# A change to a kernel

A Trainium2 kernel in raw Bass. Each change is traced through the code before it is run; then its result is given, and at the end why.

## The inputs

From the reference program:

~~~python
D_MODEL = 1024
BATCH = 1
SEQ = 256
DEPTH = 2
GRID_W = 64
CTX_LEN = 256
N_MIXERS = 3
N_MOD = 9
D_FF = 2816
MACARON_W = 0.5
NORM_EPS = 1e-6
NEG_INF = -1e9
DA_HEADS = 8
DA_HEAD_DIM = 64
DA_Q_BLOCK = 128
ROPE_BASE = 10000.0
ROPE_PAIRS = DA_HEAD_DIM // 4
NA_HEADS = 16
NA_HEAD_DIM = D_MODEL // NA_HEADS
NA_ROWS = 8
NA_COLS = 16
RW_HEAD = 64
RW_HEADS = D_MODEL // RW_HEAD
RW_DECAY_LORA = 64
RW_AAA_LORA = 64
RW_GATE_LORA = 160
RW_LN_EPS = 64e-5
HEAD_DIM = 64
N_EVEN = (DEPTH + 1) // 2
N_ODD = DEPTH // 2
D_FF_2 = ((8 * D_MODEL // 3 + 255) // 256) * 256
POOL_WINDOWS = (2, 4, 8, 16)
POOL_GROUPS = len(POOL_WINDOWS)
POOL_WIDTH = D_MODEL // 4
POOL_GC = POOL_WIDTH // POOL_GROUPS
ATTN_Q_HEADS = (3 * D_MODEL // 4) // HEAD_DIM
ATTN_KV_HEADS = ATTN_Q_HEADS // 3
GQA_GROUP = ATTN_Q_HEADS // ATTN_KV_HEADS
WINDOW = 128
ATTN_BLOCK = 128
ROPE_THETA = 10000.0
EVEN_IN = POOL_WIDTH + (ATTN_Q_HEADS + 2 * ATTN_KV_HEADS) * HEAD_DIM
CONV_CH = D_MODEL // 2
def setup_inputs(seed=0):
    out = dict(first_inputs(seed))
    for name, value in second_inputs(seed + 1).items():
        if name != "x":
            out[name + "_2"] = value
    return out
def setup_inputs(seed=0):
    import zlib
    import numpy as np
    out = dict(_drawn_inputs(seed))
    spreads = {}
    factors = {'na_rpb': 4.749,
     'ev_sink_2': 8.0,
     'cv_dw_b_2': 7.066,
     'cv_ln_g_2': 4.908,
     'cv_ln_b_2': 28.35,
     'ssm_conv_b_2': 3.985,
     'ssm_D_2': 6.189,
     'ssm_norm_w_2': 5.143}
    for name, (base, spread) in spreads.items():
        noise = np.random.default_rng([zlib.crc32(name.encode()), seed]).standard_normal(out[name].shape)
        drawn = base * np.exp(spread * noise) if base else spread * noise
        out[name] = jnp.asarray(drawn.astype(out[name].dtype))
    for name, factor in factors.items():
        out[name] = (out[name] * factor).astype(out[name].dtype)
    return out
~~~

## The kernel

This version passes the check below. Parts that the changes do not touch are left out, as marked.

~~~python
from contextlib import ExitStack
import numpy as np
import concourse.bass as bass
from concourse import mybir
F32 = mybir.dt.float32
F32R = mybir.dt.float32r
BF16 = mybir.dt.bfloat16
ACT = mybir.ActivationFunctionType
ALU = mybir.AluOpType
AX_X = mybir.AxisListType.X
P = 128
D = 1024
KT = D // P
SEQ = 256
BOTH = 2 * SEQ
DFF = 2816
FT = DFF // P
NF = FT // 2
EPS = 1e-6
HD = 64
CHUNK = 2 * P
COLS = KT * CHUNK
N_MOD = 9
GRID_W = 64
NA_H, NA_WIN = 16, 16
EV_QH = 12
CONV_K = 31
SSM_H, SSM_G = 16, 4
XBC = 2048
NEG = -1e9
FAR = -1e30
RING = 3
LEAD = 2
ADA_RING = 3
HOLD = 2, 3
EV_HEADS = [0, 3, 1, 4, 2, 5, 6, 9, 7, 10, 8, 11]
def param_columns():
    sizes = [("gain", 12 * KT), ("ada_b", 2 * N_MOD * KT),
             ("lam", 4 * HD), ("subln", 1), ("sink", EV_QH), ("pool_scale", 2), ("dw_w", 4 * CONV_K),
             ("dw_b", 4), ("ln_g", 4), ("ln_b", 4), ("cw", 16 * 4), ("cb", 16), ("a_log", 2 * SSM_H),
             ("dt_bias", 2 * SSM_H), ("skip", KT), ("ssm_norm", KT)]
    at, out = 0, {}
    for name, n in sizes:
        out[name] = (at, n)
        at += n
    return out, at
FIRST_PAIRS = [(1, 0), (1, 2), (0, 0), (0, 2), (1, 4), (1, 6), (0, 4), (0, 6)]
FIRST_CTX = [[14, 15, 0], [5, 1, 6], [7, 2, 8], [3, 9, 4], [10, 11, 12], [13]]
PASSES = [(0, 0), (0, 1), (1, 0), (1, 1), (2, 0), (2, 1), (3, 0), (3, 1)] + [(s, 0) for s in range(4, 12)]
PRES = [(s, c) for s in range(5) for c in range(2)] + [(s, 0) for s in range(5, 12)]
FFNS = [0, 2, 3, 5, 6, 8, 9, 11]
def ffn_of(s):
    return s // 3 * 2 + (s % 3 == 2)
def weight_plan():
    plan = []
    def ffn(s, c):
        plan.append((f"in{s}{'xc'[c]}", "w_ffn_in", ffn_of(s) * 2 * NF, 2 * NF, COLS))
        plan.append((f"out{s}{'xc'[c]}", "w_ffn_out", ffn_of(s) * NF, NF, COLS))
    ffn(0, 0)
    ffn(0, 1)
    plan.append(("v1x", "w_mix", 8, 4, COLS))
    plan.append(("qk1", "w_mix", 0, 8, COLS))
    plan.append(("v1c", "w_mix", 8, 4, COLS))
    plan.append(("out1x", "w_mix_out", 0, 4, COLS))
    plan.append(("out1c", "w_mix_out", 0, 4, COLS))
    for s in (2, 3):
        ffn(s, 0)
        ffn(s, 1)
    plan.append(("v4x", "w_mix", 20, 4, COLS))
    plan.append(("k4", "w_mix", 16, 4, COLS))
    plan.append(("v4c", "w_mix", 20, 4, COLS))
    plan.append(("q4", "w_mix", 12, 4, COLS))
    plan.append(("out4x", "w_mix_out", 4, 4, COLS))
    ffn(5, 0)
    ffn(6, 0)
    plan.append(("in7", "w_mix", 24, 6, COLS))
    plan.append(("out7x", "w_mix_out", 8, 4, COLS))
    ffn(8, 0)
    ffn(9, 0)
    plan.append(("in10", "w_mix", 30, 4, COLS))
    plan.append(("dt10", "w_dt", 0, 1, KT * 2 * SSM_H))
    plan.append(("in10b", "w_mix", 34, 12, COLS))
    plan.append(("out10x", "w_mix_out", 12, 6, COLS))
    ffn(11, 0)
    return plan
def ada_units(layer, m, conds):
    return [(layer, m, kt, conds) for kt in range(KT)]
def ada_plan(first):
    tiles, units = [], []
    for m in (2, 3, 4, 5, 6, 7):
# ... lines 91 to 97 stand in the diff
    for m in range(5):
        units += [[u] for u in ada_units(1, m, (0, 1))]
    for m in (5, 6, 7, 8):
        only_x = ada_units(1, m, (0,))
        units += [only_x[2 * n:2 * n + 2] for n in range(4)]
    spots = []
    for s in (2, 3):
        for c in "xc":
            spots += [first[f"in{s}{c}"] + 2 * f for f in range(NF)] + [first[f"out{s}{c}"] + j for j in range(NF)]
    tiles += [(g, *u) for g, us in zip(spots[1:], units) for u in us]
    return tiles
def build_program(nc, t, out):
    plan = weight_plan()
    slot_cols, first, count_of, source = [], {}, {}, []
    for name, src, row, n, cols in plan:
        first[name], count_of[name] = len(slot_cols), n
        slot_cols += [cols] * n
        order = [0, 2, 4, 1, 3, 5] + list(range(6, n)) if name == "in0x" else range(n)
        source += [(src, row + j) for j in order]
    n_slots = len(slot_cols)
    columns, n_columns = param_columns()
    ada = ada_plan(first)
    ada_done, ada_at = {}, {}
    for n, (g, layer, m, kt, conds) in enumerate(ada):
        ada_at.setdefault(g, []).append(n)
        ada_done[layer, m, conds] = n + 1
    first_after_da = next(n for n, a in enumerate(ada) if a[0] > first["in2x"])
    with ExitStack() as ctx:
        top = [(nc.sbuf_base + 31) // 32 * 32]
        def place(name, shape, dt, offset=None):
            item = 2 if dt == BF16 else 4
            size = (int(np.prod(shape[1:])) * item + 31) // 32 * 32
            where = top[0] if offset is None else offset
            if offset is None:
                top[0] += size
            assert where + size <= nc.sbuf_usable_end, (name, where + size, nc.sbuf_usable_end)
            return nc.alloc_sbuf_tensor_at(name, shape, dt, offset=where)
        def sem(name):
            return ctx.enter_context(nc.semaphore(name))
        raw = place("w_raw", [P, RING, COLS], F32)
        whi = place("w_high", [P, RING, COLS], F32R)
        wlo = place("w_rest", [P, RING, COLS], F32R)
        h = place("residual", [P, 4, D], F32)
        u_at = top[0]
        u = place("u_parts", [P, 2, 2, KT, SEQ], F32R)
        mix_at = top[0]
        mix_end = mix_at + 80384
        top[0] = mix_end
        post_gain = place("post_gain_row", [P, D], F32)
        t1 = place("post_term", [P, D], F32)
        xn = place("normed", [P, D], F32)
        v_cols = xn[:].rearrange("p (k q) -> p k q", q=P)
        junk = place("squares_unread", [P, D], BF16)
        par = place("params", [P, n_columns], F32)
        A = place("pre_scale", [P, 6, 2, KT], F32)
        B = place("pre_shift", [P, 6, 2, KT], F32)
        G = place("post_scale", [P, 6, 2, KT], F32)
        mod_sum = place("mod_sum", [P, 2 * N_MOD, 2, KT], F32)
        ones = place("ones", [P, P], F32)
        ident = place("identity", [P, P], F32)
        small = place("small", [P, 16], F32)
        table_out = place("table_out", [P, 40], F32)
        post_col = place("post_columns", [P, 5, 2 * len(PASSES)], F32)
        pre_col = place("pre_columns", [P, 5, 2 * len(PRES)], F32)
        ghi = place("gated_high", [P, FT, SEQ], F32R, offset=mix_at)
        glo = place("gated_rest", [P, FT, SEQ], F32R, offset=mix_at + 22528)
        fa = place("silu_out", [P, 2, 2, SEQ], F32, offset=mix_at + 45056)
        cond = place("cond_rows", [P, 2, D], F32, offset=mix_at + 49152)
        ada_w = place("ada_tiles", [P, ADA_RING, D], F32, offset=mix_at + 57344)
        gt = place("gated", [P, 2, 2, SEQ], F32, offset=mix_at + 69632)
        first_tiles = [place(f"ada_first{n}", [P, 2, D], F32, offset=mix_at + 8192 * n) for n in range(5)]
        first_tiles += [place(f"ada_first{5 + n}", [P, 2, D], F32, offset=u_at + 2 * KT * SEQ * 4 + 8192 * n)
                        for n in range(2)]
        first_tiles += [ada_w[:, 0:2]]
        first_terms = place("first_terms", [P, D], F32, offset=mix_at + 45056)
        ada_terms = place("ada_terms", [P, D], F32, offset=mix_at + 73728)
        pre_gain = place("pre_gain_row", [P, D], F32, offset=mix_at + 76288)
        lead_at = [mix_at + 49152, u_at + 2 * KT * SEQ * 4]
        lead_hi = [place(f"w_high_lead{n}", [P, COLS], F32R, offset=lead_at[n]) for n in range(2)]
        lead_lo = [place(f"w_rest_lead{n}", [P, COLS], F32R, offset=lead_at[n] + 4 * COLS) for n in range(2)]
# ... lines 178 to 185 left out
        pairs = [ctx.enter_context(nc.psum_tensor(f"banks{2 * n}{2 * n + 1}", [P, 2, 512], F32)) for n in range(4)]
        bank = [pairs[n // 2][:, n % 2] for n in range(8)]
# ... lines 188 to 244 left out
        begins = {s: first[f"in{s}x" if s in FFNS else f"in{s}"] for s in range(5, 12)}
        lead_of = {begins[s] + n: n for s in begins for n in range(2)}
        in_ring = [g for g in range(n_slots) if g not in lead_of]
        ring_pos = {g: q for q, g in enumerate(in_ring)}
# ... lines 249 to 265 left out
        def make_high(g):
            act = nc.scalar
            act.wait_ge(raw_landed[g % RING], 16 * (g // RING + 1))
            if g in lead_of:
                name = next(m for m, _, _, n, _ in plan if m.startswith("out") and first[m] + n == g - lead_of[g])
                act.wait_ge(w_used, first[name])
            elif ring_pos[g] >= RING:
# ... lines 273 to 284 left out
        def split_upto(s, c, j):
            name = f"out{s}{'xc'[c]}"
            n, g = count_of[name], first[name] + j + LEAD
            if s >= 4:
                g = min(g + (j >= n - 3), first[name] + n + 1)
# ... lines 290 to 311 left out
        def sum_first(tile, c, n):
# ... lines 313 to 319 left out
            elif n >= 2:
# ... lines 321 to 333 left out
        def sums_of_ctx(f):
            done = 2 * len(FIRST_PAIRS) + sum(len(tiles) for tiles in FIRST_CTX[:f])
            for i, tile in enumerate(FIRST_CTX[f]):
# ... lines 337 to 340 left out
        def load_ada(sp, n):
# ... lines 342 to 344 left out
            elif n:
# ... lines 346 to 348 left out
        def sum_ada(n):
# ... lines 350 to 355 left out
            for i, c in enumerate(conds):
# ... lines 357 to 380 left out
        def await_pre_mod(eng, s, c):
            layer, m = s // 3, 3 * (s % 3)
            eng.wait_ge(pre_mod_ready, 1 + max(n for n, (l, k, cs) in enumerate(pre_mods)
# ... lines 384 to 408 left out
        def y_pair(s, c, tt):
            return pairs[{(1, 0): [0, 1], (1, 1): [3, 2], (4, 0): [0, 1], (7, 0): [0, 1], (10, 0): [3, 2]}.get((s, c), [3, 1])[tt]]
        def u_pair(s, c, tt):
            if s >= 5:
                return pairs[[3, 2][tt]]
            return pairs[[3, 2][tt]] if (s, c) in ((0, 0), (1, 1), (4, 1)) else pairs[0]
        def await_y(eng, s, c, tt):
            if tt == 0:
                eng.wait_ge(y_first_done, PASSES.index((s, c)) + 1)
            else:
                name = f"out{s}{'xc'[c]}"
                eng.wait_ge(w_used, first[name] + count_of[name])
# ... lines 421 to 620 left out
        def slot_in(s, c, f, half):
            g = first[f"in{s}{'xc'[c]}"]
# ... lines 623 to 628 left out
        def ffn_in_pe(s, c):
            pe = nc.tensor
            g0, b0 = first[f"in{s}{'xc'[c]}"], gates_before(s, c)
            def half_of(f, half, tt):
# ... lines 633 to 665 left out
                elif half == 1:
# ... lines 667 to 732 left out
        def out_pe(s, c, acts_hi, acts_lo, ready=None, after=None, between=None):
            pe = nc.tensor
            name = f"out{s}{'xc'[c]}"
            g0, n = first[name], count_of[name]
            def slot(j, tt):
# ... lines 738 to 755 left out
                elif j == n - 1:
# ... lines 757 to 825 left out
        def ffn_act(s, c):
            act = nc.scalar
            g0, g1 = first[f"in{s}{'xc'[c]}"], first[f"out{s}{'xc'[c]}"]
# ... lines 829 to 870 left out
        def ffn_dve(s, c):
            g0, g1 = first[f"in{s}{'xc'[c]}"], first[f"out{s}{'xc'[c]}"]
# ... lines 873 to 939 left out
        rope_done = sem("rope_done")
# ... lines 941 to 950 left out
        total = {"taken": 0, "rope": 0, "item": 0, "copy": 0, "sum": 0, "const": 0}
# ... lines 952 to 963 left out
        attn_pt1 = place("attn_probs_turned", [P, 2, 4, P], F32, offset=turned_at + 6 * BOTH * 4)
# ... lines 965 to 967 left out
        class Projection:
            def __init__(self, s, seg, kinds, aside=None):
                self.s, self.g0, self.kinds = s, first[seg], kinds
                self.base = total["taken"]
                self.release = None
                self.n = 2 * len(kinds)
                total["taken"] += self.n
                self.aside = aside or {}
                group, self.group, self.filled = -1, [], []
                for c, kind in enumerate(kinds):
# ... lines 978 to 993 left out
            def pe_chunk(self, c, tiles=(0, 1)):
# ... lines 995 to 998 left out
                for m in tiles:
# ... lines 1000 to 1009 left out
                    elif self.free_at(c, m) is not None and not self.filled[c]:
# ... lines 1011 to 1102 left out
        class Attention:
            LEAST, SUM, INVERSE, LEAST_CTX = 0, 1, 2, 2
            def __init__(self, items, keys, sinks=None, after=None, turn=0):
                self.turn = turn
                self.items, self.keys, self.sinks, self.after = items, keys, sinks, after
                self.n0, self.s0, self.c0 = total["item"], total["sum"], total["copy"]
                self.copies = keys // SEQ
                total["item"] += len(items)
                total["copy"] += self.copies * len(items)
                if sinks:
                    total["sum"] += 2 * len(items)
# ... lines 1114 to 1116 left out
            def scores(self, i):
                return pairs[(i + self.turn) % 2]
# ... lines 1119 to 1126 left out
            def score(self, i):
                pe = nc.tensor
                it = self.items[i]
                if "ready" in it:
                    pe.wait_ge(*it["ready"])
                if i >= 2:
                    pe.wait_ge(att_exp, 2 * (self.n0 + i - 1))
                for j in range(2):
                    ins = pe.matmul(self.scores(i)[:, j, 0:self.keys], it["q"][j], it["k"][j], start=True, stop=True)
                ins.then_inc(att_scored, 1)
            def pe(self):
                pe = nc.tensor
                n = len(self.items)
                for i in range(2, n + 3):
                    if i < n:
                        self.score(i)
# ... lines 1143 to 1154 left out
                    if i >= 3:
                        t_, it = i - 3, self.items[i - 3]
# ... lines 1157 to 1167 left out
            def exponentials(self, i):
# ... lines 1169 to 1176 left out
                if self.sinks:
                    for j in range(2):
                        head = self.items[i]["head"] + j
                        act.activation(sink_e[:, 2 * i + j:2 * i + j + 1], pcol("sink", head, head + 1), ACT.Exp,
                                       bias=self.col(self.LEAST, i, j)).then_inc(att_sum, 1)
            def act(self):
                act = nc.scalar
                n = len(self.items)
                nk = self.keys // P
                for i in range(2, n + 3):
# ... lines 1187 to 1201 left out
                    if i >= 3:
                        t_, it = i - 3, self.items[i - 3]
                        act.wait_ge(att_pv, self.n0 + t_ + 1)
                        act.activation(it["out"][0], self.out_bank(t_), ACT.Copy).then_inc(att_high, 1)
            def least(self, i):
                dve = nc.vector
                it = self.items[i]
# ... lines 1209 to 1219 left out
            def dve(self):
                dve = nc.vector
                n = len(self.items)
                for i in range(1, n + 4):
# ... lines 1224 to 1237 left out
                    if i >= 4:
                        t_, it = i - 4, self.items[i - 4]
# ... lines 1240 to 1253 left out
        def shift_act(r0, t_, ps, scale):
            act = nc.scalar
            if t_ >= 4:
                act.wait_ge(rope_done, r0 + t_ - 3)
# ... lines 1258 to 1261 left out
        def rope_dve(r0, t_, m, src, cos, sin, taken):
            dve = nc.vector
            dve.wait_ge(proj_taken, taken)
            if t_:
                dve.wait_ge(rope_done, r0 + t_)
            link(dve, dve.tensor_tensor(ta[:, 0, 0:SEQ], src[:, m, 0:SEQ], cos, ALU.mult))
            link(dve, dve.tensor_tensor(ta[:, 1, 0:SEQ], shifted[:, t_ % 4], sin, ALU.mult))
            dve.tensor_tensor(src[:, m, 0:SEQ], ta[:, 0, 0:SEQ], ta[:, 1, 0:SEQ], ALU.add).then_inc(rope_done, 1)
        class DiffAttention:
            def __init__(self, s=1):
# ... lines 1272 to 1279 left out
                last = [bank[4], bank[5]]
                self.proj = Projection(s, "v1x", ["tx"] * 4 + ["fb"] * 8 + ["tc"] * 4, {14: last, 15: last})
                self.e = place("da_exp", [P, 4, BOTH], F32, offset=mix_at + 69632)
                self.r0 = total["rope"]
                total["rope"] += 16
                total["const"] += 1
                self.const = total["const"]
                items = []
                for hh in range(KT):
                    for qt in range(4):
                        k0 = 0 if qt < 2 else SEQ
                        keys = BOTH - k0
                        items.append({
                            "maps": [(self.qk[j * HD:(j + 1) * HD, hh, qt * P:(qt + 1) * P],
                                      self.qk[j * HD:(j + 1) * HD, 8 + hh, k0:BOTH]) for j in range(2)],
                            "keys": keys,
                            "v": [self.v[:, kt, hh * P:(hh + 1) * P] for kt in range(k0 // P, 4)]})
                self.items = items
                names = ["scored", "max", "exp", "probs", "turned", "copied", "pv", "taken", "mean", "root", "inverse",
                         "scaled", "o_turned", "high", "rest"]
                self.sem = {n: sem("da_" + n) for n in names}
            def loads(self, sp):
                sp.dma_start(self.rope[:], t["rope1"]).then_inc(const_landed, 16)
            def pe(self, pe):
                for c in range(14):
                    mixer_chunk_pe(self.proj, 1, c)
                pe.wait_ge(proj_taken, self.proj.base + 24)
                self.score(0)
                self.proj.pe_chunk(14)
                pe.wait_ge(proj_taken, self.proj.base + 28)
                self.score(1)
                self.proj.pe_chunk(15)
                self.attend_pe()
            def out(self, pe):
                def tokens(part, c):
                    return lambda k, tt: part[:, k, c * SEQ + tt * P:c * SEQ + (tt + 1) * P]
                def turn_last(j):
                    if j == 0:
                        for hh in range(4, KT):
                            self.turn_head(hh)
                def after(j):
                    if j == 0:
                        turn_pe(2, 0, 0)
                out_pe(1, 0, tokens(self.ohi, 0), tokens(self.olo, 0),
                       ready=lambda k, tt: pe.wait_ge(self.sem["rest"], k + 1), after=turn_last)
                out_pe(1, 1, tokens(self.ohi, 1), tokens(self.olo, 1), after=after,
                       between=lambda: turn_pe(2, 0, 1))
            def act(self, act):
                g0 = self.proj.g0
                for c in range(16):
                    if c == 0:
                        ctx_act(1, c)
                    highs(g0 + c + LEAD)
                    if c == 0:
                        post_take_root(0, 1, 1)
                    if c == 1:
                        ctx_act(1, c)
                    if c >= 14:
                        self.exponentials(c - 14)
                    act.wait_ge(w_used, g0 + c + 1)
                    for m in range(2):
                        e, ps = 2 * c + m, self.proj.bank_of(c, m)
                        if 4 <= c < 12:
                            scale = 0.125 if e < 16 else 1.0
                            act.activation(self.qk[:, e - 8], ps, ACT.Copy, scale=scale)
                            ins = shift_act(self.r0, e - 8, ps, scale)
                            ins.then_inc(proj_taken, 1)
                        elif c % 2:
                            v = self.v[:, m if c < 4 else 2 + m, c % 4 // 2 * 512:(c % 4 // 2 + 1) * 512]
                            act.activation(v, ps, ACT.Copy).then_inc(proj_taken, 2)
                    if c == 2:
                        ctx_act(1, c)
                    if c == 3:
                        attention_setup_act(act)
                self.attend_act()
                self.root(1)
                for hh in range(4, KT):
                    self.high(hh)
            def dve(self, dve):
                g0 = self.proj.g0
# ... lines 1360 to 1365 stand in the diff
                    else:
                        ctx_dve(1, c)
                    if c == 3:
                        attention_setup_dve(dve)
                    sums_at(g0 + c)
                    if c == 5:
                        dve.wait_ge(const_landed, 16 * self.const)
                    if 5 <= c <= 12:
# ... lines 1374 to 1381 stand in the diff
                self.inverse(1)
                for hh in range(4, KT):
                    self.scale(hh)
                for hh in range(4, KT):
                    self.rest(hh)
            MINUS_MAX, SUM, REST = 0, 1, 2
            def maps_of(self, i):
                return slice(2 * (i % 2), 2 * (i % 2) + 2)
            def ratio(self, i):
                return attn_cols[:, self.REST, i:i + 1]
            def of_batch(self, n, what):
                at = 16 * n
                pairs_of = lambda row, j: attn_cols[:, row].rearrange("p (i j) -> p j i", j=2)[:, j, at:at + 16]
                return {"sum": pairs_of(self.SUM, 0), "mean": pairs_of(self.MINUS_MAX, 0),
                        "root": pairs_of(self.MINUS_MAX, 1),
                        "square": attn_cols[:, self.REST, 32 + at:48 + at],
                        "inverse": attn_cols[:, self.REST, at:at + 16]}[what]
            def o_bank(self, t_):
                return bank[4 + t_ % 2 * 3][:, 0:P]
            def turned_head(self, hh):
                return bank[5 if hh < 4 else 4 + (hh + 1) % 4]
# ... lines 1403 to 1416 stand in the diff
            def exponentials(self, i):
                act, S = nc.scalar, self.sem
                keys = self.items[i]["keys"]
                act.wait_ge(S["max"], i + 1)
                if i >= 2:
                    act.wait_ge(S["probs"], i - 1)
                for j in range(2):
                    m = 2 * i + j
                    act.activation(self.e[:, m % 4, 0:keys], self.scores(i)[:, j, 0:keys], ACT.Exp,
                                   bias=attn_cols[:, self.MINUS_MAX, m:m + 1],
                                   accum_out=attn_cols[:, self.SUM, m:m + 1]).then_inc(S["exp"], 1)
            def largest(self, i):
                dve, S = nc.vector, self.sem
                dve.wait_ge(S["scored"], i + 1)
                dve.tensor_reduce(attn_cols[:, self.MINUS_MAX, 2 * i:2 * i + 2],
                                  self.scores(i)[:, :, 0:self.items[i]["keys"]], AX_X, ALU.max, negate=True)\
                    .then_inc(S["max"], 1)
            def attend_pe(self):
# ... lines 1435 to 1441 stand in the diff
                    if 2 <= i < n + 2:
                        t_ = i - 2
                        pe.wait_ge(S["probs"], t_ + 1)
                        if t_:
                            pe.wait_ge(S["copied"], t_)
                        for kt in range(self.items[t_]["keys"] // P):
                            ins = pe.transpose(bank[6][:, kt * P:(kt + 1) * P],
                                               attn_p[:, t_ % 2, kt * P:(kt + 1) * P], ident[:])
                        ins.then_inc(S["turned"], 1)
                    if i >= 3:
                        t_ = i - 3
                        vs = self.items[t_]["v"]
                        pe.wait_ge(S["copied"], t_ + 1)
                        if t_ >= 2:
                            pe.wait_ge(S["taken"], t_ - 1)
                        for kt, v in enumerate(vs):
                            ins = pe.matmul(self.o_bank(t_), attn_pt1[:, t_ % 2, kt], v, start=kt == 0,
                                            stop=kt == len(vs) - 1)
                        ins.then_inc(S["pv"], 1)
                    for hh in self.at_step(i, 22):
                        self.turn_head(hh)
            def attend_act(self):
                act, S = nc.scalar, self.sem
                n = len(self.items)
                for i in range(2, n + 3):
                    if 2 <= i < n + 2:
                        t_ = i - 2
                        nk = self.items[t_]["keys"] // P
                        act.wait_ge(S["turned"], t_ + 1)
                        if t_ >= 2:
                            act.wait_ge(S["pv"], t_ - 1)
                        act.activation(attn_pt1[:, t_ % 2, 0:nk],
                                       bank[6][:, 0:nk * P].rearrange("p (k q) -> p k q", q=P),
                                       ACT.Copy).then_inc(S["copied"], 1)
                    if i < n:
                        self.exponentials(i)
                    if i == n:
                        load_table(ACT.Sqrt)
                    if i >= 3:
                        t_ = i - 3
                        act.wait_ge(S["pv"], t_ + 1)
                        act.activation(self.o[:, t_], self.o_bank(t_), ACT.Copy)
                        if t_ >= 8:
                            act.wait_ge(S["taken"], t_ - 7)
                        act.activation(junk[:, t_ % 8 * P:(t_ % 8 + 1) * P], self.o_bank(t_), ACT.Square, scale=P ** -0.5,
                                       accum_out=attn_cols[:, self.REST, 32 + t_:33 + t_]).then_inc(S["taken"], 1)
                    if i == 20:
                        self.root(0)
                    for hh in self.at_step(i, 23):
                        self.high(hh)
            def attend_dve(self):
                dve, S = nc.vector, self.sem
                n = len(self.items)
                for i in range(1, n + 2):
                    if 2 <= i < n:
                        self.largest(i)
                    if 1 <= i <= n:
                        t_ = i - 1
                        keys = self.items[t_]["keys"]
                        dve.wait_ge(S["exp"], 2 * t_ + 2)
                        link(dve, dve.reciprocal(self.ratio(t_), attn_cols[:, self.SUM, 2 * t_ + 1:2 * t_ + 2]))
                        link(dve, dve.scalar_tensor_tensor(self.ratio(t_), self.ratio(t_), minus_lam,
                                                           attn_cols[:, self.SUM, 2 * t_:2 * t_ + 1], ALU.mult,
                                                           ALU.mult))
                        if t_ >= 2:
                            dve.wait_ge(S["turned"], t_ - 1)
                        e = self.e[:, self.maps_of(t_), 0:keys]
                        dve.scalar_tensor_tensor(attn_p[:, t_ % 2, 0:keys], e[:, 1], self.ratio(t_), e[:, 0], ALU.mult,
                                                 ALU.add).then_inc(S["probs"], 1)
                    if i == 19:
                        self.mean(0)
                    if i == 21:
                        self.inverse(0)
                    for hh in self.at_step(i, 21):
                        self.scale(hh)
                    for hh in self.at_step(i, 24):
                        self.rest(hh)
            def mean(self, n):
                dve, S = nc.vector, self.sem
                dve.wait_ge(S["taken"], 16 * n + 16)
                link(dve, dve.tensor_tensor(self.of_batch(n, "mean"), self.of_batch(n, "sum"), self.of_batch(n, "sum"),
                                            ALU.mult))
                dve.scalar_tensor_tensor(self.of_batch(n, "mean"), self.of_batch(n, "mean"), EPS,
                                         self.of_batch(n, "square"), ALU.mult, ALU.add).then_inc(S["mean"], 1)
            def root(self, n):
                nc.scalar.wait_ge(self.sem["mean"], n + 1)
                nc.scalar.activation(self.of_batch(n, "root"), self.of_batch(n, "mean"), ACT.Sqrt)\
                    .then_inc(self.sem["root"], 1)
            def inverse(self, n):
                nc.vector.wait_ge(self.sem["root"], n + 1)
                nc.vector.reciprocal(self.of_batch(n, "inverse"), self.of_batch(n, "root"))\
                    .then_inc(self.sem["inverse"], 1)
            def scale(self, hh):
                dve, S = nc.vector, self.sem
                dve.wait_ge(S["inverse"], hh // 4 + 1)
                for t_ in range(4 * hh, 4 * hh + 4):
                    ins = dve.tensor_scalar(self.o[:, t_], self.o[:, t_], attn_cols[:, self.REST, t_:t_ + 1], None,
                                            ALU.mult)
                ins.then_inc(S["scaled"], 1)
            def turn_head(self, hh):
                pe, S = nc.tensor, self.sem
                pe.wait_ge(S["scaled"], hh + 1)
                if 1 <= hh <= 4:
                    pe.wait_ge(S["rest"], hh)
                for qt in range(4):
                    ins = pe.transpose(self.turned_head(hh)[:, qt * P:(qt + 1) * P], self.o[:, 4 * hh + qt], ident[:])
# ... lines 1548 to 1559 left out
        class Neighbourhood:
            def __init__(self, s=4):
# ... lines 1562 to 1574 left out
                items = []
                for pair in range(KT):
                    for qt in range(2):
                        cols = slice(qt * P, (qt + 1) * P)
                        both = (2 * pair, 2 * pair + 1)
                        items.append({
                            "q": [self.q[heads_in(hh), pair, cols] for hh in both],
                            "k": [self.k[heads_in(hh), pair, :] for hh in both],
                            "bias": [self.bias[:, 2 * hh + qt] for hh in both],
                            "v": [lambda kt, hh=hh: self.v[:, kt, hh * HD:(hh + 1) * HD] for hh in both],
                            "out": (self.ohi[:, pair, cols], self.olo[:, pair, cols])})
                self.att = Attention(items, BOTH, after={"pe": self.banks_taken_pe, "dve": lambda i: None})
# ... lines 1587 to 1597 left out
            def pe(self, pe):
# ... lines 1599 to 1601 left out
                self.att.score(0)
                self.proj.pe_chunk(14)
                pe.wait_ge(proj_taken, self.proj.base + 28)
                self.att.score(1)
# ... lines 1606 to 1611 left out
            def act(self, act):
                g0 = self.proj.g0
                for c in range(16):
# ... lines 1615 to 1624 left out
                    for m in range(2):
# ... lines 1626 to 1630 left out
                        elif c >= 12:
# ... lines 1632 to 1652 left out
        class Even:
            def __init__(self, s=7):
# ... lines 1655 to 1666 left out
                self.r0 = total["rope"]
# ... lines 1668 to 1670 left out
                self.mixed, self.taken, self.done = sem("pool_mixed"), sem("pool_taken"), sem("pool_done")
                items = []
                for n in range(0, EV_QH, 2):
                    kvs = [EV_HEADS[n + j] // 3 for j in range(2)]
                    assert [kv % 2 for kv in kvs] == [0, 1]
                    for qt in range(2):
                        cols = slice(qt * P, (qt + 1) * P)
                        items.append({
                            "q": [self.q[heads_in(j), 2 + n // 2, cols] for j in range(2)],
                            "k": [self.q[heads_in(j), kvs[j] // 2, :] for j in range(2)],
                            "bias": [self.const_tile[:, qt * SEQ:(qt + 1) * SEQ]] * 2, "head": n,
                            "v": [lambda kt, kv=kv: self.v[:, kt, kv * HD:(kv + 1) * HD] for kv in kvs],
                            "ready": (rope_done, self.r0 + 3 + n // 2),
                            "out": (self.ohi[:, 2 + n // 2, cols], self.olo[:, 2 + n // 2, cols])})
                self.att = Attention(items, SEQ, sinks=True, after={"pe": self.last_turns_pe, "dve": self.last_turns_dve},
# ... lines 1686 to 1689 left out
            def last_turns_dve(self, i):
                if 1 <= i < 3:
                    t_ = 5 + i
                    rope_dve(self.r0, t_, t_, self.q, self.rope[:, 0:SEQ], self.rope[:, SEQ:],
# ... lines 1694 to 1702 left out
            def pe(self, pe):
# ... lines 1704 to 1708 left out
                for c in range(1, 5):
# ... lines 1710 to 1722 left out
                    if c == 3:
                        pe.wait_ge(self.taken, 2)
# ... lines 1725 to 1730 left out
                self.att.score(0)
                self.proj.pe_chunk(5, (0,))
                pe.wait_ge(proj_taken, self.proj.base + 8)
                self.att.score(1)
# ... lines 1735 to 1741 left out
            def act(self, act):
                g0 = self.proj.g0
                load_table(ACT.Exp)
                for c in range(6):
# ... lines 1746 to 1750 left out
                    for m in range(2):
# ... lines 1752 to 1754 left out
                        elif c >= 2:
                            scale = 1.0 if e < 6 else -0.125
                            act.activation(self.q[:, e - 4], ps[:, 0:SEQ], ACT.Copy, scale=scale)
                            ins = shift_act(self.r0, e - 4, ps, scale)
                            ins.then_inc(proj_taken, 1)
                    if c == 2:
                        for n in range(2):
                            act.wait_ge(self.mixed, n + 1)
                            act.activation(self.pooled[:, n], bank[6 + n][:, 0:SEQ], ACT.Copy).then_inc(self.taken, 1)
                    if c == 3:
                        act.wait_ge(self.mixed, 3)
                        for n in range(2):
                            act.activation(self.ohi[:, n], bank[4 + n][:, 0:SEQ], ACT.Copy,
                                           scale=pcol("pool_scale", n, n + 1)).then_inc(self.taken, 1)
                self.att.act()
            def dve(self, dve):
                g0 = self.proj.g0
                for c in range(6):
# ... lines 1773 to 1780 left out
                    if c >= 3:
                        for t_ in (2 * c - 6, 2 * c - 5):
                            rope_dve(self.r0, t_, t_, self.q, self.rope[:, 0:SEQ], self.rope[:, SEQ:],
                                     self.proj.base + 4 + t_ + 1)
                    if c == 4:
                        for n in range(2):
                            dve.wait_ge(self.taken, 3 + n)
# ... lines 1788 to 1810 left out
        class Odd:
# ... lines 1812 to 1818 left out
            def __init__(self, s=10):
# ... lines 1820 to 1850 left out
                self.base = total["taken"]
# ... lines 1852 to 1961 left out
            def act(self, act):
# ... lines 1963 to 1967 left out
                for c in range(17):
# ... lines 1969 to 1998 left out
                    elif c == 4:
# ... lines 2000 to 2171 left out
            def exponents(self, hh):
                return pairs[3 - hh % 2].rearrange("p a n -> p (a n)")
# ... lines 2174 to 2203 left out
            def pe(self, pe):
# ... lines 2205 to 2236 left out
                for hh in range(SSM_H):
# ... lines 2238 to 2262 left out
                    for n, (way, st, (a, b), (l0, l1)) in enumerate(self.PARTS):
# ... lines 2264 to 2323 left out
        for n, (g, *_) in enumerate(ada):
            if first_after_da <= n < first_after_da + ADA_RING:
                spot = first["in2x"] + 2
            else:
                spot = first["in0x"] + 8 if n < ADA_RING else ada[n - ADA_RING][0] + AHEAD
            ada_after.setdefault(spot, []).append(n)
        store_after = {ada[ada_done[l, m, cs] - 1][0] + AHEAD + 1: 3 * l + m // 3 for l, m, cs in post_mods}
        store_spot = {s: g for g, s in store_after.items()}
        gain_spots = {(0, 0): 0, (0, 1): first["in0c"] + 1, (1, 0): first["v1x"] + 1, (1, 1): first["out1c"] + 1,
                      (2, 0): first["in2x"] + 1, (2, 1): first["in2c"] + 1, (3, 0): first["in3x"] + 1,
                      (3, 1): first["in3c"] + 1, (4, 0): first["v4x"] + 1, (7, 0): first["in7"] + 1,
                      (10, 0): first["in10"] + 1}
        for s in (5, 6, 8, 9, 11):
            gain_spots[s, 0] = first[f"in{s}x"] + 3
        gain_after = {}
        for (s, c), g in gain_spots.items():
            gain_after.setdefault(max(g + AHEAD, store_spot.get(s, 0)), []).append((s, c))
        pre_gain_after = {gain_spots[s - 1, 0] + AHEAD: s for s in range(6, 12)}
        mixer_after = {first["in0c"] + 4: 1, first["v4x"] + AHEAD: 4, first["in7"] + AHEAD - 1: 7, first["in10"] + AHEAD: 10}
        def between_slots(sp, g):
            if g == first["in2x"] + 2:
# ... lines 2345 to 2355 left out
            if g in mixer_after:
                s = mixer_after[g]
                if s > 1:
                    sp.wait_ge(w_used, first["v4x" if s == 4 else f"in{s}"] + 2 * (s > 4))
# ... lines 2360 to 2518 left out
    both = np.stack([a.reshape(2, 4, P, NF, CHUNK), b.reshape(2, 4, P, NF, CHUNK)], axis=4)
# ... lines 2520 to 2530 left out
    row, qc, kc = np.arange(4), np.arange(GRID_W), np.arange(GRID_W)
# ... lines 2532 to 2537 left out
    t_ = np.arange(SEQ)
# ... lines 2539 to 2559 left out
    sums = np.stack([le, le.T]).reshape(2, 2, P, SEQ).transpose(2, 0, 1, 3)
# ... lines 2561 to 2573 left out
def kernel(**inputs):
    import concourse.bacc as bacc
    from concourse.bass_utils import run_bass_kernel_spmd
    v = {k: np.asarray(a) for k, a in inputs.items()}
# ... lines 2578 to 2628 left out
    columns, n_columns = param_columns()
    params = np.zeros((P, n_columns), f)
    for name, (o, n) in columns.items():
# ... lines 2632 to 2634 left out
    arrays = {name: np.ascontiguousarray(a) for name, a in arrays.items()}
    nc = bacc.Bacc("TRN2", target_bir_lowering=False, num_devices=1, dynamic_dma_scratch_size=1024)
    t = {name: nc.dram_tensor(f"in_{name}", a.shape, mybir.dt.from_np(a.dtype), kind="ExternalInput").ap()
         for name, a in arrays.items()}
# ... lines 2639 to 2641 left out
    r = run_bass_kernel_spmd(nc, [{f"in_{name}": a for name, a in arrays.items()}], core_ids=[0])
    got = r.results[0]["out_x"]
    return got.reshape(1, SEQ, D)
~~~

## The check

Each version is built for the chip and then run in the instruction-level simulator with its race detector on. The run must end, and the outputs must be finite and agree with the reference within bounds. A version can fail by a data race, a semaphore race, a deadlock, NaN or inf, wrong values, a read of memory that it has not written, or a refusal by the build. The simulator fills memory that was never written with NaN and refuses most reads of bytes that still belong to an earlier tile.

## Change 1, to the kernel above

~~~diff
--- before.py
+++ after.py
@@ -91,7 +91,7 @@
         units += [[u] for u in ada_units(0, m, (0, 1))]
     spots = [first["in0x"] + 2 * f for f in range(6, NF)] + [first["out0x"] + j for j in range(NF)]
     spots += [first["in0c"] + 2 * f for f in range(NF)] + [first["out0c"] + j for j in range(NF - 1)]
-    spots += [first["v1x"] + 3] + [first["qk1"] + j for j in range(8)] + [first["v1c"] + j for j in range(2)]
+    spots += [first["v1x"] + 3] + [first["qk1"] + j for j in (0, 1, 2, 2, 3, 4, 5, 5, 6, 7)]
     assert len(units) == len(spots), (len(units), len(spots))
     tiles += [(g, *u) for g, us in zip(spots, units) for u in us]
     units = [[u] for u in ada_units(0, 8, (0, 1))]
@@ -1360,6 +1360,10 @@
                 for c in range(16):
                     if c == 0:
                         ctx_dve(1, c)
+                    if c == 13:
+                        self.largest(0)
+                    if c == 15:
+                        self.largest(1)
                     rests(g0 + c + LEAD)
                     if c == 0:
                         post_add(0, 1, 1)
@@ -1374,8 +1378,6 @@
                         for m in (2 * c - 10, 2 * c - 9):
                             rope_dve(self.r0, m, m, self.qk, self.rope[:, 0:SEQ], self.rope[:, SEQ:],
                                      self.proj.base + 8 + m + 1)
-                    if c >= 14:
-                        self.largest(c - 14)
                 dve.wait_ge(w_used, g0 + 16)
                 self.attend_dve()
                 self.mean(1)
@@ -1403,14 +1405,23 @@
             def at_step(self, i, first_step):
                 return [hh for hh in range(4) if i == first_step + 3 * hh]
             def scores(self, i):
-                return pairs[(i + 1) % 2]
+                hh, qt = divmod(i, 4)
+                if qt < 2:
+                    return pairs[(hh + qt + 1) % 2]
+                return pairs[(hh + 1) % 2][:, qt - 2].rearrange("p (j n) -> p j n", j=2)
             def score(self, i):
                 pe, S = nc.tensor, self.sem
                 it = self.items[i]
-                if i % 4 == 0:
-                    pe.wait_ge(rope_done, self.r0 + KT + i // 4 + 1)
-                if i >= 2:
-                    pe.wait_ge(S["exp"], 2 * i - 2)
+                hh, qt = divmod(i, 4)
+                if qt == 0:
+                    pe.wait_ge(rope_done, self.r0 + KT + hh + 1)
+                    if hh:
+                        pe.wait_ge(S["exp"], 2 * (i - 3) + 2)
+                elif qt == 1:
+                    if hh:
+                        pe.wait_ge(S["exp"], 2 * (i - 2) + 2)
+                else:
+                    pe.wait_ge(S["exp"], 2 * (i - qt) + 2)
                 for j, (q, k) in enumerate(it["maps"]):
                     ins = pe.matmul(self.scores(i)[:, j, 0:it["keys"]], q, k, start=True, stop=True)
                 ins.then_inc(S["scored"], 1)
@@ -1435,7 +1446,12 @@
                 pe, S = nc.tensor, self.sem
                 n = len(self.items)
                 for i in range(2, n + 3):
-                    if i < n:
+                    if i % 4 == 2 and i < n:
+                        self.score(i)
+                        self.score(i + 1)
+                    if i % 4 == 3 and i + 1 < n:
+                        self.score(i + 1)
+                    if i % 4 == 1 and i < n:
                         self.score(i)
                     if i == 3:
                         pe.wait_ge(proj_taken, self.proj.base + self.proj.n)
~~~

### Trace

1. The hunks, in order.
 - Ada spots: the last ten spots become `qk1 + (0, 1, 2, 2, 3, 4, 5, 5, 6, 7)` in place of `qk1 + 0..7` and `v1c + 0..1`. This touches the `ada_w` ring and `ada_terms`.
 - DVE loop: `largest(0)` moves to the head of c = 13 and `largest(1)` to the head of c = 15, both ahead of `rests`.
 - The removed `if c >= 14` block held those two calls.
 - `scores`: new map from item to banks 0-3, where items with qt >= 2 take half of a pair, one bank for both maps.
 - `score`: new waits on `exp`.
 - `attend_pe`: new order of score calls.

2. Ada spots: does the assertion hold? The units are 6 × 8 = 48. The spots are 5 + 11 + 11 + 10 + 1 + 10 = 48. Units 38 and 39 (m = 6, kt 6 and 7) stay at `qk1`+0 and +1; only the m = 7 units 40..47 move, to 2, 2, 3, 4, 5, 5, 6, 7. `ada_at.setdefault(g, []).append(n)` takes two entries per slot.

3. Can a tile be loaded too late for its sum? The load of n sits at `ada[n - ADA_RING][0] + AHEAD`. The smallest gap between n-3 and n in the new list is 2 slots (0 to the second 2, 1 to 3). The layer 1 plan places two units per spot on consecutive output slots, a gap of 1, under the same formula. The value of `AHEAD` and the body of `load_ada` are left out; on the printed lines the new gap is not the tightest one.

4. Why do the spots matter to the earlier maximum? `ada_terms` is at mix_at+73728..77824, and `da_exp` is at mix_at+69632 with 4 × 512 × 4 = 8192 bytes, ending at 77824. They overlap on maps 2 and 3, which `exponentials(1)` writes. The last sum is now at DVE c = 11 (`qk1`+7 is g0+11), ahead of `largest(0)` at c = 13 and `largest(1)` at c = 15, on which the exponentials wait. The overlap stays ordered as far as the printed lines go; the body of `sum_ada` is left out.

5. Can `largest(0)` at c = 13 block its own producer? It waits for scored >= 1. PE must finish chunk 13, which needs `rests(g0+13)`, done at DVE c = 11, and `proj_taken` at base+24, from ACT c <= 11. At c = 11, `shift_act` for t_ = 15 waits rope_done r0+12, reached at DVE c = 10. `score(0)` waits r0+9, reached at c = 9. No circle here.

6. `largest(1)` at c = 15 needs chunk 14 and `proj_taken` base+28. Slot g0+14 was split at DVE c = 12, and ACT takes chunks 12 and 13 before `exponentials(0)` at its c = 14. That exponential needs max 1, given at DVE c = 13. DVE c = 14 needs ACT's high of g0+16, issued at the head of ACT c = 14. No circle either.

7. Order in `attend_pe`: i = 2 scores 2 and 3; i = 3 scores 4; i = 4 none; i = 5 scores 5; i = 6 scores 6 and 7; i = 7 scores 8; i = 30 scores 30 and 31; i = 31 none, since 32 < 32 fails. Each item is scored once and in order, so `scored` still counts item i at i+1.

8. Bank reuse. Item 0 is in banks 2-3, item 1 in 0-1, item 2 in bank 2, item 3 in bank 3, item 4 in 0-1, item 5 in 2-3, item 6 in bank 0, item 7 in bank 1, item 8 in 2-3.
 - Items 2 and 3 wait exp >= 2 (item 0 read).
 - Item 4 waits exp >= 4 (item 1 read).
 - Item 5 waits exp >= 8 (items 2 and 3 read).
 - Items 6 and 7 wait exp >= 10; item 8 waits 12.
 - The last head: items 30 and 31 wait 2·28+2 = 58.
 Exp(i) waits max i+1, so the DVE read of the bank has ended as well. Readers of the old contents are covered.

9. Deadlock in the steady loop? At PE i = 5 the wait is exp >= 8. ACT i = 3 gives it after turned >= 2 (PE i = 3) and max 4 (DVE i = 3, with item 3 scored at PE i = 2). At i = 9 the wait is exp >= 16: ACT i = 7 needs turned >= 6 from PE i = 7 and max 8 from item 7, scored at PE i = 6. Every wait points to an earlier PE step.

10. Shapes: `pairs[..][:, qt - 2]` is [P, 512] and becomes [P, 2, 256]; keys for qt >= 2 are 512 - 256 = 256. The reduction gives [P, 2] and `[:, j, 0:256]` is in range. The second start=True clears written bits over the bank, not data, and neither half accumulates afterwards, so the values of the first half stand.

11. Which array rows do the two matmuls of one item use? `"maps": [(self.qk[j * HD:(j + 1) * HD, hh, ...` gives j = 0 on partitions 0-63 and j = 1 on 64-127. The row tiles therefore start at 0 and 64. Before, `self.scores(i)[:, j, 0:keys]` put j = 0 and j = 1 in different banks even for 256 keys, and `Attention.score` does the same with its head halves. Now for item 2 the outputs are bank 2 columns 0-255 and bank 2 columns 256-511, on all four quadrants.

12. Does anything order the second write after the first? In `for j, (q, k) in enumerate(it["maps"])` no wait stands between them, and only the last carries `then_inc(S["scored"], 1)`. The Trainium skill's PSUM page says that different row tiles cannot access one bank at the same time, that software must synchronise them, and that two such writes in one bank and quadrant raise a collision. Its TensorE page says that matmuls in distinct row groups run concurrently, a few ns apart; in-order start and end therefore does not separate two overlapping writes. With 256 columns each, the streams overlap almost wholly. The suspicion stands, for items 2, 3, 6, 7 up to 30, 31.

13. After the loop, `out_pe` writes pairs 0 and 1. PE has waited for probs 32 and copied 32, hence exp of item 31, so those banks are free.

14. Weighing: the counts, waits, order and overlaid bytes all close on printed lines. The one open place is the pair of unsynchronised matmuls from row tiles 0 and 64 into one bank, met first at item 2. It concerns disjoint bytes on one engine, so a checker that relies on PE queue order alone could let it by. The forecast is a PSUM bank conflict, with real doubt over whether the check reports it.

Verdict before the run: it fails with a data race (chance of passing: 42 in 100).

### Result

The version failed with a data race.

~~~text
PsumBankConflict: PSUM bank conflict (core 0): PE WRITE(banks23) and the earlier PE WRITE(banks23) both use PSUM bank 2, partitions 0-31, and nothing orders them: the earlier instruction is PE instruction #2317 and engine PE is only synchronized with PE instructions through #2266. PSUM collision: two Tensor Engine matmuls from different row tiles (stationary operands at SBUF partitions 0 and 64, tiling mode 64x128) write the same PSUM bank quadrant (partitions 0-127 and 0-127) without ordering. The PE array runs different row tiles of one tiling mode concurrently; on trn2 this is NRT error 1004 (PSUM_COLLISION) at 4 or more fp32 columns per matmul and silently wrong sums at 1-2 columns.
Prior Instruction I-13812 :  PE Matmult wait:S[da_exp]>=2 out=[dt.float32@banks23_set:[[1024, 128], [1, 256]]] in=[dt.float32@da_qk_97_set+4352:[[8192, 64], [1, 256]], dt.float32@da_qk_97_set+256:[[8192, 64], [1, 128]]] start_tensor_calc=True stop_tensor_calc=True tile_size=(64, 128) tile_position=(0, 0) 
Current Instruction I-13813 :  PE Matmult out=[dt.float32@banks23_set+256:[[1024, 128], [1, 256]]] in=[dt.float32@da_qk_97_set+528640:[[8192, 64], [1, 256]], dt.float32@da_qk_97_set+524544:[[8192, 64], [1, 128]]] start_tensor_calc=True stop_tensor_calc=True tile_size=(64, 128) tile_position=(64, 0)  update:S[da_scored]++1
~~~

## Trying a fix

Step 12 found it: I-13812 and I-13813 are item 2's two matmuls, row tiles 0 and 64, both in bank 2. The second needs a wait on the first. `S["scored"]` can supply it, counted per matmul, while each item keeps its own bank for its readers.

~~~diff
--- before.py
+++ after.py
@@ -1424,6 +1424,8 @@
                     pe.wait_ge(S["exp"], 2 * (i - qt) + 2)
                 for j, (q, k) in enumerate(it["maps"]):
+                    if j and qt >= 2:
+                        pe.wait_ge(S["scored"], 2 * i + 1)
                     ins = pe.matmul(self.scores(i)[:, j, 0:it["keys"]], q, k, start=True, stop=True)
-                ins.then_inc(S["scored"], 1)
+                    ins.then_inc(S["scored"], 1)
             def exponentials(self, i):
                 act, S = nc.scalar, self.sem
@@ -1439,5 +1441,5 @@
             def largest(self, i):
                 dve, S = nc.vector, self.sem
-                dve.wait_ge(S["scored"], i + 1)
+                dve.wait_ge(S["scored"], 2 * i + 2)
                 dve.tensor_reduce(attn_cols[:, self.MINUS_MAX, 2 * i:2 * i + 2],
                                   self.scores(i)[:, :, 0:self.items[i]["keys"]], AX_X, ALU.max, negate=True)\
~~~

Items are scored in order, so 2i+1 means that the first matmul of item i has completed, and 2i+2 that both have. The maximum now waits for 2i+2, and the total is 64. Item 3 keeps bank 3 while item 2 is read in bank 2, and the `exp` waits order reuse across row tiles. A left-out user of `scored`, or a hidden fault in the moved sums, remains the risk; both look small. Chance of passing: 86 in 100.

The patched version passed the check.

The run confirms that the wait on `scored` orders the two row tiles, and that the doubled counts fit every user of it; the patched version was not run on a chip. The patch cures the fault and keeps the packed banks, the new score order and the moved maxima. It gives up the overlap of the two maps in items with `qt >= 2`. The printed lines show no second place to mend.

## Why change 1 failed

The deciding rule is on the Trainium skill's PSUM page: different row tiles may not access one PSUM bank at the same time, and software must order them. Disjoint columns do not help, because the collision is judged by bank and quadrant. Before the change, `pairs[(i + 1) % 2]` with `[:, j, ...]` gave each map its own bank. That page measured error 1004 at 4 or more fp32 columns, so the same error is to be expected on a chip (not run for this kernel).

The trace in hindsight. Steps 11 and 12 decided it. Step 13 is false in "`out_pe` writes pairs 0 and 1": that holds for `(1, 0)` only, since `y_pair` gives `(1, 1): [3, 2]`. Step 2 is false in "only the m = 7 units 40..47 move": unit 40 was at `qk1`+2 already and stays there, so units 41..47 move. These hold on recount: 48 spots, exp waits 4, 8, 10, 12 and 58, and the 73728 to 77824 overlap. Step 14's doubt, that a checker relying on PE queue order "could let it by", is settled: it tracks row tiles. Steps 3 and 4 rested on the unprinted `AHEAD`, `load_ada` and `sum_ada`, and steps 5 and 6 on the unprinted body of `rests`. Step 14's "all close on printed lines" therefore claims too much. The patched version kept those spots, the earlier maxima and the new order of scores, and it passed, so the run bears these steps out in their result.

To carry over. When matmul outputs are packed closer in PSUM, check the start partitions of the operands of every two matmuls that now share a bank and quadrant: different row tiles of one tiling mode need separate banks or quadrants, or an ordering between them, even for disjoint columns issued back to back on the Tensor Engine.
